# A change to a kernel

A Trainium2 kernel in Tile. Each change is traced through the code before it is run; then its result is given, and at the end why.

## The reference

~~~python
import math
import jax, jax.numpy as jnp
from jax import lax
import numpy as np
D_MODEL = 1024
BATCH = 1
SEQ = 2048
DEPTH = 1
MIX_WIDTH = D_MODEL
GLA_WIDTH = MIX_WIDTH // 2
GLA_HEADS = 4
GLA_DV = GLA_WIDTH // GLA_HEADS
GLA_DK = GLA_DV // 2
GLA_KEY_WIDTH = GLA_HEADS * GLA_DK
GATE_RANK = 16
GATE_TAU = 16.0
CHUNK = 64
FNET_WIDTH = MIX_WIDTH - GLA_WIDTH
FNET_GROUPS = 4
FNET_GDIM = FNET_WIDTH // FNET_GROUPS
LN_EPS = 1e-5
RMS_EPS = 1e-6
DEEPNORM_ALPHA = (2.0 * DEPTH) ** 0.25
DEEPNORM_BETA = (8.0 * DEPTH) ** -0.25
_SPLITS = [GLA_KEY_WIDTH,
           GLA_KEY_WIDTH,
           GLA_WIDTH,
           GATE_RANK,
           GATE_RANK,
           GLA_WIDTH,
           FNET_WIDTH,
           FNET_WIDTH]
IN_WIDTH = sum(_SPLITS)
_OFFSETS = list(np.cumsum(_SPLITS)[:-1])
kernel_name = "hybrid_gla_fnet_deepnorm_encoder"
def _gla_chunked(q, k, v, log_a):
    B, S, H, DK = q.shape
    DV = v.shape[-1]
    n = S // CHUNK
    def to_chunks(t):
        return t.reshape(B, n, CHUNK, H, t.shape[-1]).transpose(1, 0, 3, 2, 4)
    qc, kc, vc, gc = (to_chunks(t) for t in (q, k, v, log_a))
    bc = jnp.cumsum(gc, axis=3)
    mask = jnp.tril(jnp.ones((CHUNK, CHUNK), dtype=bool))[:, :, None]
    def step(state, inp):
        qi, ki, vi, bi = inp
        b_last = bi[:, :, -1:, :]
        diff = bi[:, :, :, None, :] - bi[:, :, None, :, :]
        decay = jnp.exp(jnp.where(mask, diff, -jnp.inf))
        scores = jnp.einsum('bhid,bhjd,bhijd->bhij', qi, ki, decay)
        o = (jnp.einsum('bhij,bhjv->bhiv', scores, vi)
             + jnp.einsum('bhid,bhdv->bhiv', qi * jnp.exp(bi), state))
        k_dec = ki * jnp.exp(b_last - bi)
        state = (jnp.exp(b_last)[:, :, 0, :, None] * state
                 + jnp.einsum('bhjd,bhjv->bhdv', k_dec, vi))
        return state, o
    state0 = jnp.zeros((B, H, DK, DV), jnp.float32)
    _, o = lax.scan(step, state0, (qc, kc, vc, bc))
    return o.transpose(1, 0, 3, 2, 4).reshape(B, S, H, DV)
def _layernorm(x, g, b):
    xf = x.astype(jnp.float32)
    mu = jnp.mean(xf, axis=-1, keepdims=True)
    var = jnp.mean(jnp.square(xf - mu), axis=-1, keepdims=True)
    y = (xf - mu) * lax.rsqrt(var + LN_EPS) * g.astype(jnp.float32) + b.astype(jnp.float32)
    return y.astype(x.dtype)
def setup_inputs(seed: int = 0) -> dict:
    key = jax.random.key(seed)
    ks = jax.random.split(key, 12)
    x = jax.random.normal(ks[0], (BATCH, SEQ, D_MODEL), jnp.float32)
    w_in = jax.random.normal(ks[1], (DEPTH, D_MODEL, IN_WIDTH), jnp.float32) * D_MODEL ** -0.5
    v0, v1 = 2 * GLA_KEY_WIDTH, 2 * GLA_KEY_WIDTH + GLA_WIDTH
    w_in = w_in.at[:, :, v0:v1].multiply(DEEPNORM_BETA)
    w_gate_up_fwd = jax.random.normal(ks[2], (DEPTH, GATE_RANK, GLA_KEY_WIDTH), jnp.float32) * GATE_RANK ** -0.5
    b_gate_fwd = jax.random.normal(ks[3], (DEPTH, GLA_KEY_WIDTH), jnp.float32) * 0.1
    w_gate_up_bwd = jax.random.normal(ks[4], (DEPTH, GATE_RANK, GLA_KEY_WIDTH), jnp.float32) * GATE_RANK ** -0.5
    b_gate_bwd = jax.random.normal(ks[5], (DEPTH, GLA_KEY_WIDTH), jnp.float32) * 0.1
    gla_norm_g = 1.0 + 0.02 * jax.random.normal(ks[6], (DEPTH, GLA_WIDTH), jnp.float32)
    w_fnet = jax.random.normal(ks[7], (DEPTH, FNET_GROUPS, FNET_GDIM, FNET_GDIM), jnp.float32) * FNET_GDIM ** -0.5
    w_out = jax.random.normal(ks[8], (DEPTH, MIX_WIDTH, D_MODEL), jnp.float32) * (MIX_WIDTH ** -0.5 * DEEPNORM_BETA)
    ln_g = 1.0 + 0.02 * jax.random.normal(ks[9], (DEPTH, D_MODEL), jnp.float32)
    ln_b = 0.02 * jax.random.normal(ks[10], (DEPTH, D_MODEL), jnp.float32)
    return {"x": x, "w_in": w_in, "w_gate_up_fwd": w_gate_up_fwd, "b_gate_fwd": b_gate_fwd,
            "w_gate_up_bwd": w_gate_up_bwd, "b_gate_bwd": b_gate_bwd, "gla_norm_g": gla_norm_g,
            "w_fnet": w_fnet, "w_out": w_out, "ln_g": ln_g, "ln_b": ln_b}
def reference(x, w_in, w_gate_up_fwd, b_gate_fwd, w_gate_up_bwd, b_gate_bwd, gla_norm_g,
              w_fnet, w_out, ln_g, ln_b):
    B, S, _ = x.shape
    f32 = jnp.float32
    for l in range(DEPTH):
        proj = jnp.einsum('bsd,de->bse', x, w_in[l])
        q, k, v, gf_lr, gb_lr, z_gla, u, z_fnet = jnp.split(proj, _OFFSETS, axis=-1)
        qh = (q.astype(f32) * (GLA_DK ** -0.5)).reshape(B, S, GLA_HEADS, GLA_DK)
        kh = k.astype(f32).reshape(B, S, GLA_HEADS, GLA_DK)
        vh = v.astype(f32).reshape(B, S, GLA_HEADS, GLA_DV)
        log_af = jax.nn.log_sigmoid(
            jnp.einsum('bsr,rk->bsk', gf_lr.astype(f32), w_gate_up_fwd[l].astype(f32))
            + b_gate_fwd[l].astype(f32)) / GATE_TAU
        log_ab = jax.nn.log_sigmoid(
            jnp.einsum('bsr,rk->bsk', gb_lr.astype(f32), w_gate_up_bwd[l].astype(f32))
            + b_gate_bwd[l].astype(f32)) / GATE_TAU
        log_af = log_af.reshape(B, S, GLA_HEADS, GLA_DK)
        log_ab = log_ab.reshape(B, S, GLA_HEADS, GLA_DK)
        o_fwd = _gla_chunked(qh, kh, vh, log_af)
        flip = lambda t: jnp.flip(t, axis=1)
        o_bwd = flip(_gla_chunked(flip(qh), flip(kh), flip(vh), flip(log_ab)))
        o = o_fwd + o_bwd
        o = o * lax.rsqrt(jnp.mean(jnp.square(o), axis=-1, keepdims=True) + RMS_EPS)
        o = o.reshape(B, S, GLA_WIDTH) * gla_norm_g[l].astype(f32)
        y_gla = o * jax.nn.silu(z_gla.astype(f32))
        ug = u.astype(f32).reshape(B, S, FNET_GROUPS, FNET_GDIM)
        uf = jnp.fft.fft2(ug, axes=(1, 3), norm='ortho').real.astype(f32)
        uf = jnp.einsum('bsgc,gcd->bsgd', uf, w_fnet[l].astype(f32)).reshape(B, S, FNET_WIDTH)
        y_fnet = uf * jax.nn.silu(z_fnet.astype(f32))
        mix = jnp.concatenate([y_gla, y_fnet], axis=-1).astype(x.dtype)
        y = jnp.einsum('bse,ed->bsd', mix, w_out[l])
        x = _layernorm(DEEPNORM_ALPHA * x + y, ln_g[l], ln_b[l])
    return x
_drawn_inputs = setup_inputs
def setup_inputs(seed=0):
    import zlib
    import numpy as np
    out = dict(_drawn_inputs(seed))
    spreads = {}
    factors = {'w_gate_up_fwd': 4.062,
     'b_gate_fwd': 8.0,
     'w_gate_up_bwd': 3.977,
     'b_gate_bwd': 8.0,
     'gla_norm_g': 8.0,
     'ln_g': 2.85,
     'ln_b': 2.921}
    for name, (base, spread) in spreads.items():
        noise = np.random.default_rng([zlib.crc32(name.encode()), seed]).standard_normal(out[name].shape)
        drawn = base * np.exp(spread * noise) if base else spread * noise
        out[name] = __import__('jax').numpy.asarray(drawn.astype(out[name].dtype))
    for name, factor in factors.items():
        out[name] = (out[name] * factor).astype(out[name].dtype)
    return out
~~~

## The kernel

This version passes the check below. Parts that the changes do not touch are left out, as marked.

~~~python
import math
from contextlib import ExitStack
import numpy as np
import concourse.bass as bass
import concourse.tile as tile
from concourse import mybir
F32 = mybir.dt.float32
F32R = mybir.dt.float32r
BF16 = mybir.dt.bfloat16
U8 = mybir.dt.uint8
I32 = mybir.dt.int32
AF = mybir.ActivationFunctionType
ALU = mybir.AluOpType
PSUM = bass.MemoryType.PSUM
DRAM = bass.MemoryType.DRAM
P = 128
SEQ = 2048
DM = 1024
KB = DM // P
BLK = 256
NBLK = SEQ // BLK
NCH = SEQ // P
H = 4
TAU = 16.0
ALPHA = 2.0 ** 0.25
LN_EPS = 1e-5
RMS_EPS64 = 64e-6
MID = 63
LIMIT = 28.0
CAP = math.exp(LIMIT + 1.0)
def f32(ap):
    return ap.bitcast(F32)
class Kern:
    def __init__(self, tc, ctx, a):
        self.tc, self.nc, self.ctx, self.a = tc, tc.nc, ctx, a
    def pool(self, name, bufs=1, space=None, ctx=None):
        kw = {} if space is None else {"space": space}
        return (ctx or self.ctx).enter_context(self.tc.tile_pool(name=name, bufs=bufs, **kw))
    def split(self, hi, lo, src, lo_eng=None, hi_eng=None):
        nc = self.nc
        if hi_eng is None:
            nc.scalar.copy(out=hi, in_=src)
        else:
            hi_eng.tensor_copy(out=hi, in_=src)
        (lo_eng or nc.vector).tensor_tensor(out=lo, in0=src, in1=f32(hi), op=ALU.subtract)
    def load_w(self, tag, src, nkb, cols, eng=None):
        nc = self.nc
        w = self.wpool.tile([P, 2, nkb, cols], F32R, name=tag + "_w", tag=tag)
        for k in range(nkb):
            for c in range(0, cols, 512):
                cs = slice(c, c + 512)
                raw = self.xpool.tile([P, 512], F32, name="wraw", tag="wraw", bufs=4)
                nc.sync.dma_start(out=raw, in_=src[:, k, cs])
                self.split(w[:, 0, k, cs], w[:, 1, k, cs], raw, eng, eng)
        return w
    def load_first(self):
        nc, a = self.nc, self.a
        w = self.wpool.tile([P, 2, KB, 512], F32R, name="wA_w", tag="wA")
        halves = []
        for hf in range(2):
            xr = self.xpool.tile([P, 4, BLK], F32, name="xraw", tag="xraw", bufs=2)
            t = self.xpool.tile([P, 2, 4, BLK], F32R, name="xhl", tag="xhl", bufs=4)
            halves.append(t)
            for k in range(4):
                kb = 4 * hf + k
                nc.sync.dma_start(out=xr[:, k], in_=a["xt"][0, :, kb, :])
                wr = self.xpool.tile([P, 512], F32, name="wraw", tag="wraw", bufs=4)
                nc.sync.dma_start(out=wr, in_=a["w_u"][:, kb, :])
                self.split(t[:, 0, k], t[:, 1, k], xr[:, k])
                self.split(w[:, 0, kb], w[:, 1, kb], wr)
        return halves, w
    def load_x(self, b, lo_eng=None):
        nc = self.nc
        halves = []
        for hf in range(2):
            raw = self.xpool.tile([P, 4, BLK], F32, name="xraw", tag="xraw", bufs=2)
            nc.sync.dma_start(out=raw, in_=self.a["xt"][b, :, 4 * hf:4 * hf + 4, :])
            t = self.xpool.tile([P, 2, 4, BLK], F32R, name="xhl", tag="xhl", bufs=4)
            self.split(t[:, 0], t[:, 1], raw, lo_eng)
            halves.append(t)
        return halves
    def proj_t(self, ps, xh, w, c0):
        for k in range(KB):
            x = xh[k // 4]
            for i, (s, m) in enumerate(((0, 0), (0, 1), (1, 0))):
                self.nc.tensor.matmul(ps, w[:, s, k, c0:c0 + P], x[:, m, k % 4, :],
                                      start=(k == 0 and i == 0), stop=(k == KB - 1 and i == 2))
    def proj_n(self, ps, xh, w, t, c0, cols, ks=range(KB)):
        for k in ks:
            x = xh[k // 4]
            for i, (s, m) in enumerate(((0, 0), (0, 1), (1, 0))):
                self.nc.tensor.matmul(ps, x[:, s, k % 4, t * P:(t + 1) * P], w[:, m, k, c0:c0 + cols],
                                      start=(k == 0 and i == 0), stop=(k == KB - 1 and i == 2))
    def ps(self, tag, shape, bufs):
        return self.psum.tile(shape, F32, name=tag, tag=tag, bufs=bufs)
    def mm(self, shape):
        return self.ps("mm", shape, 4)
    def pa(self, shape):
        return self.ps("pa", shape, 2)
    def pg(self, shape):
        return self.ps("pg", shape, 2)
    def run(self):
        nc, a = self.nc, self.a
        self.const = self.pool("const")
        self.dram = self.pool("scr", space=DRAM)
        self.psum = self.pool("psum", space=PSUM)
        d = self.dram
        self.u_d = [d.tile([P, 512], F32, name=f"u_d{n}") for n in range(NCH)]
        self.zf_d = [d.tile([P, 4, BLK], F32, name=f"zf_d{b}") for b in range(NBLK)]
        self.zg_d = [d.tile([P, 4, BLK], F32, name=f"zg_d{b}") for b in range(NBLK)]
        self.mf_d = d.tile([P, 4, SEQ], F32, name="mf_d")
        self.q_d = [d.tile([P, 4, BLK], F32, name=f"q_d{b}") for b in range(NBLK)]
        self.oi_d = [d.tile([P, 2, 512], F32, name=f"oi_d{b}") for b in range(NBLK)]
        with ExitStack() as ctx:
            self.open_main(ctx)
            with ExitStack() as fctx:
                self.fpool = self.pool("pf", ctx=fctx)
                self.phase1()
                self.phase2()
            self.phase3()
            self.phase4()
        self.general()
    def open_main(self, ctx):
        self.mctx = ctx
        self.wpool = self.pool("wts", ctx=ctx)
        self.xpool = self.pool("xs", ctx=ctx)
    def phase1(self):
        nc, a = self.nc, self.a
        with ExitStack() as ctx:
            st = self.pool("p1", ctx=ctx)
            x0, wu = self.load_first()
            self.gn = self.const.tile([P, 4], F32, name="gn")
            nc.sync.dma_start(out=self.gn, in_=a["gn"])
            wz = self.load_w("wB", a["w_zf"], KB, 512)
            for b in range(NBLK):
                xh = x0 if b == 0 else self.load_x(b)
                pu = [self.mm([P, 512]) for _ in range(2)]
                if b == 0:
                    for k in range(KB):
                        for t in range(2):
                            self.proj_n(pu[t], xh, wu, t, 0, 512, (k,))
                for t in range(2):
                    ps = pu[t]
                    if b > 0:
                        self.proj_n(ps, xh, wu, t, 0, 512)
                    us = st.tile([P, 512], F32, name="us", tag="us", bufs=3)
                    nc.vector.tensor_copy(out=us, in_=ps)
                    nc.sync.dma_start(out=self.u_d[2 * b + t], in_=us)
                zs = st.tile([P, 4, BLK], F32, name="zs", tag="zs", bufs=2)
                for c in range(4):
                    ps = self.mm([P, BLK])
                    self.proj_t(ps, xh, wz, c * P)
                    nc.scalar.activation(out=zs[:, c], in_=ps, func=AF.Silu)
                nc.sync.dma_start(out=self.zf_d[b], in_=zs)
                if b == 3:
                    self.wzg = self.load_w("wC", a["w_zg"], KB, 512)
                if b == 5:
                    ident = self.ident = self.const.tile([P, P], F32, name="ident")
                    nc.sync.dma_start(out=ident, in_=a["ident"])
                    mf = self.mf = self.const.tile([P, P], F32, name="mf")
                    nc.sync.dma_start(out=mf, in_=a["maskf"])
                    mb = self.mb = self.const.tile([P, 512], U8, name="mb")
                    nc.vector.tensor_scalar(out=mb.rearrange("p (h i) -> p h i", h=4),
                                            in0=mf.rearrange("p (o i) -> p o i", o=1).broadcast_to([P, 4, P]),
                                            scalar1=0.0, scalar2=None, op0=ALU.is_equal)
                    wgr = self.xpool.tile([97, 512], F32, name="wgr", tag="wraw", bufs=4)
                    wg = self.wg = self.const.tile([98, 512], F32R, name="wg")
                    wgl = self.xpool.tile([97, 512], F32R, name="wgl", tag="wraw", bufs=4)
                    nc.sync.dma_start(out=wgr, in_=a["wg"])
                    nc.scalar.copy(out=wg[0:97], in_=wgr)
                    nc.vector.tensor_tensor(out=wgl, in0=wgr, in1=f32(wg[0:97]), op=ALU.subtract)
                    nc.vector.tensor_copy(out=wg[64:96], in_=f32(wgl[64:96]))
                    wlo_d = self.dram.tile([1, 512], F32, name="wlo_d")
                    nc.sync.dma_start(out=wlo_d, in_=f32(wgl[96:97]))
                    nc.sync.dma_start(out=f32(wg[97:98]), in_=wlo_d)
                if b == 4:
                    cs = self.xpool.tile([P, 2, P], F32, name="cs", tag="wraw", bufs=4)
                    nc.sync.dma_start(out=cs, in_=a["cs"])
                    wf = self.xpool.tile([P, 512], F32, name="wf", tag="wraw", bufs=4)
                    nc.sync.dma_start(out=wf, in_=a["wf"])
                    wcs = self.wcs = self.fpool.tile([P, 2, 2, 512], F32R, name="wcs")
                    for i in range(2):
                        ps = self.pa([P, 512])
                        nc.tensor.matmul(ps, cs[:, i], wf, start=True, stop=True)
                        self.split(wcs[:, i, 0], wcs[:, i, 1], ps)
    def phase2(self):
        nc, a = self.nc, self.a
        with ExitStack() as ctx:
            fp = self.pool("p2", ctx=ctx)
            et = self.wpool.tile([P, 2, 9, 384], F32R, name="et", tag="wB")
            for k in range(9):
                raw = self.xpool.tile([P, 384], F32, name="eraw", tag="wraw", bufs=4)
                nc.sync.dma_start(out=raw, in_=a["etab"][:, k])
                self.split(et[:, 0, k], et[:, 1, k], raw)
            wcs = self.wcs
            def zg_block(b):
                xh = self.load_x(b, nc.gpsimd)
                for c in range(4):
                    zs = fp.tile([P, BLK], F32, name="zs2", tag="zs2", bufs=4)
                    ps = self.mm([P, BLK])
                    self.proj_t(ps, xh, self.wzg, c * P)
                    self.last_silu = nc.scalar.activation(out=zs, in_=ps, func=AF.Silu)
                    nc.scalar.activation(out=zs, in_=zs, func=AF.Copy, scale=self.gn[:, c:c + 1])
                    nc.sync.dma_start(out=self.zg_d[b][:, c], in_=zs)
                    yield
            fw = self.wpool.tile([P, 56, P], F32, name="fw", tag="wA")
            def fft(g, out):
                V = nc.vector
# ... lines 209 to 220 left out
                def stt(out, x, s, y, op=ALU.add):
                    V.scalar_tensor_tensor(out=out, in0=x, scalar=float(s), in1=y, op0=ALU.mult, op1=op)
                def tt(out, x, y, op):
                    V.tensor_tensor(out=out, in0=x, in1=y, op=op)
                ADD, SUB = ALU.add, ALU.subtract
                e, o = eo[:, 0:8], eo[:, 8:16]
                F, D = tm[:, 0:4], tm[:, 4:8]
                tt(F, e[:, 0:4], e[:, 4:8], ADD)
                tt(D, e[:, 0:4], e[:, 4:8], SUB)
                BR = lambda k: bb[:, k]
                BI = lambda k: bb[:, 8 + k]
# ... lines 232 to 243 left out
                A = tm[:, 0:3]
                B = tm[:, 3:6]
# ... lines 246 to 267 left out
                for i, (lo, st) in enumerate(((1, 1), (3, 1), (5, 1), (0, 7))):
                    t = fp.tile([P, 2, 4, P], F32R, name="bhl", tag="bhl", bufs=4)
# ... lines 270 to 277 left out
            def stage2(g, bt, ks):
                yhl = fp.tile([P, 2, 2, 256], F32R, name="yhl", tag="yhl", bufs=2)
# ... lines 280 to 296 left out
            def mixdown(g, ks, yhl, yv):
# ... lines 298 to 314 left out
                qs = fp.tile([P, 2, P], F32, name="qs", tag="qs")
# ... lines 316 to 320 left out
            def gate_f(g, yf):
                for b in range(NBLK):
                    zf = fp.tile([P, BLK], F32, name="zfl", tag="zfl", bufs=3)
                    nc.sync.dma_start(out=zf, in_=self.zf_d[b][:, g, :])
                    yb = yf[:, b * BLK:(b + 1) * BLK]
                    nc.gpsimd.tensor_tensor(out=yb, in0=yb, in1=zf, op=ALU.mult)
                    if b % 2:
                        bs = slice((b - 1) * BLK, (b + 1) * BLK)
                        nc.sync.dma_start(out=self.mf_d[:, g, bs], in_=yf[:, bs])
            def fnet_pe():
# ... lines 331 to 336 left out
                for g in range(4):
                    nb = []
                    nf = fft(g + 1, nb) if g < 3 else iter(())
                    yf = fp.tile([P, SEQ], F32, name="yf", tag="yf", bufs=2)
# ... lines 341 to 357 left out
            def zg_all():
                for b in range(NBLK):
                    yield from zg_block(b)
            ga, gb = zg_all(), fnet_pe()
            def wvg_load():
                w = self.wvg = self.wpool.tile([P, 2, KB, 544], F32R, name="wA_w", tag="wA")
                raws = []
                for k in range(KB + 4):
                    if k < KB:
                        raw = self.xpool.tile([P, 512], F32, name="wraw", tag="wraw", bufs=4)
                        nc.sync.dma_start(out=raw, in_=a["w_vg"][:, k, 0:512])
                        raws.append((raw, w[:, 0, k, 0:512], w[:, 1, k, 0:512]))
                    elif k == KB:
                        raw = self.xpool.tile([P, KB, 32], F32, name="wraw", tag="wraw", bufs=4)
# ... lines 372 to 392 left out
    def phase3(self):
        nc, a = self.nc, self.a
        V = nc.vector
        S = self.wpool.tile([P, NCH, 512], F32, name="S", tag="wC")
        self.S = S
        nc.gpsimd.memset(S[0:64, 0, :], 0.0)
        nc.gpsimd.memset(S[64:128, NCH - 1, :], 0.0)
        cmid = self.const.tile([P, NCH, 4], F32, name="cmid")
        cend = self.const.tile([P, NCH, 4], F32, name="cend")
        cst = self.const.tile([P, NCH, 4], F32, name="cst")
        alpha = self.const.tile([P, NCH, 4], F32, name="alpha")
# ... lines 404 to 410 left out
        with ExitStack() as ctx:
            gp = self.pool("p3", ctx=ctx)
            rst = gp.tile([P, 2, 512], BF16, name="rst")
# ... lines 414 to 417 left out
            one = gp.tile([P, 1], F32, name="one")
            nc.vector.memset(one, 1.0)
            def gate_evac(pg_, t, rn):
                sl = pg_[:, 240:272]
                nc.scalar.copy(out=rn[:, t, 0:32].bitcast(F32R), in_=sl)
                V.tensor_copy(out=rn[:, t, 64:96], in_=rn[:, t, 0:32])
                V.tensor_tensor(out=rn[:, t, 32:64].bitcast(F32R), in0=sl, in1=rn[:, t, 0:32], op=ALU.subtract)
            state = {}
            def pw_part(xh, t, blk):
                pw = self.mm([P, 272])
                self.proj_n(pw, xh, wvg, t, 272, 272)
                v = gp.tile([P, 512], F32, name="v", tag="v", bufs=4)
                blk["v"].append(v)
                gate_evac(pw, t, blk["rn"])
                nc.scalar.copy(out=v[:, 272:512], in_=pw[:, 0:240])
            def pv_part(xh, t, blk):
                pv = self.mm([P, 272])
                self.proj_n(pv, xh, wvg, t, 0, 272)
                nc.scalar.copy(out=blk["v"][t][:, 0:272], in_=pv)
            def gates(b, blk):
                rn = blk["rn"]
                tp = self.pg([P, 2, P])
                R = gp.tile([98, BLK], F32R, name="R", tag="R", bufs=1)
# ... lines 441 to 444 left out
                g = gp.tile([P, 4, BLK], F32, name="g", tag="g", bufs=2)
                zs = []
                for i in range(2):
                    z = self.pg([P, 2, BLK])
                    for h in range(2):
                        hh = 2 * i + h
                        nc.tensor.matmul(z[:, h], wg[:, hh * P:(hh + 1) * P], R, start=True, stop=True)
                    gi = g[:, 2 * i:2 * i + 2]
                    nc.scalar.activation(out=gi, in_=z, func=AF.Abs)
                    with self.tc.issue_after(self.preload.ins):
                        nc.scalar.activation(out=gi, in_=gi, func=AF.Exp, scale=-1.0)
                    nc.scalar.activation(out=gi, in_=gi, func=AF.Ln, bias=one, scale=1.0)
                    V.scalar_tensor_tensor(out=gi, in0=z, scalar=0.0, in1=gi, op0=ALU.min, op1=ALU.subtract)
                c = gp.tile([P, 4, BLK], F32, name="c", tag="c", bufs=2)
                g2 = g.rearrange("p h t -> p (h t)")
                c2 = c.rearrange("p h t -> p (h t)")
                r2 = rst.rearrange("p t s -> p (t s)")
                V.tensor_tensor_scan(out=c2[0:64], data0=r2[0:64], data1=g2[0:64], initial=0.0,
                                     op0=ALU.mult, op1=ALU.add)
                V.tensor_tensor_scan(out=c2[64:128, ::-1], data0=r2[64:128, ::-1], data1=g2[64:128, ::-1], initial=0.0,
                                     op0=ALU.mult, op1=ALU.add)
                c8 = c.rearrange("p h (t j) -> p (h t) j", j=P)
                g8 = g.rearrange("p h (t j) -> p (h t) j", j=P)
                V.tensor_tensor(out=g8, in0=c8, in1=c8[:, :, MID:MID + 1].broadcast_to([P, 8, P]), op=ALU.subtract)
                cv = c.rearrange("p h (t j) -> p t h j", j=P)
                gv = g.rearrange("p h (t j) -> p t h j", j=P)
                cs_ = slice(2 * b, 2 * b + 2)
                V.tensor_copy(out=cmid[:, cs_], in_=cv[:, :, :, MID])
                V.tensor_copy(out=cend[0:64, cs_], in_=gv[0:64, :, :, P - 1])
                V.tensor_copy(out=cend[64:128, cs_], in_=gv[64:128, :, :, 0])
                V.tensor_copy(out=cst[0:64, cs_], in_=gv[0:64, :, :, 0])
                V.tensor_copy(out=cst[64:128, cs_], in_=gv[64:128, :, :, P - 1])
                eq = c
                nc.scalar.activation(out=eq, in_=g, func=AF.Exp, scale=1.0 / TAU)
                nc.scalar.activation(out=g, in_=g, func=AF.Exp, scale=-1.0 / TAU)
                blk["eq"], blk["ek"] = eq, g
            def scaled(o, e, ps):
                for par in range(2):
                    for dr in range(2):
                        ds = slice(64 * dr, 64 * dr + 64)
                        V.scalar_tensor_tensor(out=o[ds, par::2], in0=e[ds, par::2], scalar=CAP,
                                               in1=ps[64 * par:64 * par + 64], op0=ALU.min, op1=ALU.mult)
                return o
            def qk(xh, c0):
                ps = self.mm([P, 2, BLK])
                for i in range(2):
                    self.proj_t(ps[:, i], xh, wqk, c0 + i * P)
                return ps
            def gla_a(b, t, blk):
                q, k = blk["q"], blk["k"]
                ts_ = slice(t * P, (t + 1) * P)
                af = self.pa([P, 4, P])
                ab = self.pa([P, 4, P])
                for h in range(4):
                    nc.tensor.matmul(af[:, h], k[0:64, h, ts_], q[0:64, h, ts_], start=True, stop=True)
                for h in range(4):
                    nc.tensor.matmul(ab[:, h], k[64:128, h, ts_], q[64:128, h, ts_], start=True, stop=True)
                kt = self.pg([P, 4, P])
                for h in range(4):
                    nc.tensor.transpose(kt[:, h], k[:, h, ts_], ident)
                at = gp.tile([P, 4, P], F32, name="at", tag="at", bufs=2)
                V.tensor_tensor(out=at, in0=af, in1=mf.rearrange("p (o i) -> p o i", o=1).broadcast_to([P, 4, P]), op=ALU.mult)
                V.copy_predicated(at.rearrange("p h i -> p (h i)"), mb, ab.rearrange("p h i -> p (h i)"))
                ks = gp.tile([P, 4, P], F32, name="ks", tag="ks", bufs=2)
                nc.scalar.copy(out=ks, in_=kt)
                blk["at"], blk["ks"] = at, ks
            def gla_b(b, t, blk):
                n = 2 * b + t
                at, ks, v = blk["at"], blk["ks"], blk["v"][t]
                up = self.pg([P, 512])
                for h in range(4):
                    nc.tensor.matmul(up[:, h * P:(h + 1) * P], ks[:, h], v[:, h * P:(h + 1) * P], start=True, stop=True)
                if n + 1 < NCH:
                    nc.scalar.copy(out=S[0:64, n + 1], in_=up[0:64])
                if n > 0:
                    nc.scalar.copy(out=S[64:128, n - 1], in_=up[64:128])
                op = self.pg([P, 512])
                for h in range(4):
                    nc.tensor.matmul(op[:, h * P:(h + 1) * P], v[:, h * P:(h + 1) * P], at[:, h], start=True, stop=True)
                nc.scalar.copy(out=blk["oi"][:, t], in_=op)
                if t == 1 and b < NBLK - 1:
                    nc.sync.dma_start(out=self.oi_d[b], in_=blk["oi"])
            def alphas(b):
                n0, n1 = 2 * b, 2 * b + 1
                lo = max(n0 - 1, 0)
                tf = gp.tile([P, 2, 4], F32, name="tf", tag="tf", bufs=2)
                m = n1 - lo
                V.tensor_tensor(out=tf[0:64, 0:m], in0=cend[0:64, lo:n1], in1=cmid[0:64, lo + 1:n1 + 1], op=ALU.add)
                V.tensor_tensor(out=tf[64:128, 0:m], in0=cend[64:128, lo + 1:n1 + 1], in1=cmid[64:128, lo:n1], op=ALU.add)
                nc.scalar.activation(out=alpha[0:64, lo:n1], in_=tf[0:64, 0:m], func=AF.Exp, scale=1.0 / TAU)
                nc.scalar.activation(out=alpha[64:128, lo + 1:n1 + 1], in_=tf[64:128, 0:m], func=AF.Exp, scale=1.0 / TAU)
            prev = None
            for b in range(NBLK):
                xh = self.load_x(b)
                rn = gp.tile([P, 2, 96], F32, name="rn", tag="rn", bufs=2)
                blk = {"v": [], "rn": rn}
                pw_part(xh, 0, blk)
                if prev:
                    gla_a(b - 1, 0, prev)
                pw_part(xh, 1, blk)
                if b == 0:
                    pv_part(xh, 0, blk)
                    pv_part(xh, 1, blk)
                gates(b, blk)
                alphas(b)
                if prev:
                    gla_b(b - 1, 0, prev)
                    gla_a(b - 1, 1, prev)
                qps = qk(xh, 0)
                blk["q"] = scaled(self.px.tile([P, 4, BLK], F32, name="qp", tag="qp", bufs=2), blk["eq"], qps)
                if prev:
                    gla_b(b - 1, 1, prev)
                    self.chain_f(2 * b - 2, 2 * b)
                if b > 0:
                    pv_part(xh, 0, blk)
                if b == NBLK - 1:
                    pv_part(xh, 1, blk)
                kps = qk(xh, 256)
                blk["k"] = scaled(gp.tile([P, 4, BLK], F32, name="kp", tag="kp"), blk["ek"], kps)
                blk["oi"] = self.px.tile([P, 2, 512], F32, name="oi", tag="oi", bufs=2)
                if b < NBLK - 1:
                    nc.sync.dma_start(out=self.q_d[b], in_=blk["q"])
                if 0 < b < NBLK - 1:
                    pv_part(xh, 1, blk)
                prev = blk
            b = NBLK
            self.p4_start(prev)
            for t in range(2):
                gla_a(b - 1, t, prev)
                gla_b(b - 1, t, prev)
                self.outp(self.head[NCH - 1 - t], [4, 5, 6, 7])
            self.chain_f(2 * b - 2, 2 * b)
            self.find_range(gp)
    def find_range(self, gp):
        V, nc = self.nc.vector, self.nc
        fl = gp.tile([P, NCH * 4], F32, name="fl")
        V.scalar_tensor_tensor(out=fl, in0=self.cend.rearrange("p n h -> p (n h)"), scalar=-1.0,
                               in1=self.cst.rearrange("p n h -> p (n h)"), op0=ALU.mult, op1=ALU.max)
        fm = gp.tile([P, 2], F32, name="fm")
        V.tensor_reduce(out=fm[:, 0:1], in_=fl, axis=mybir.AxisListType.X, op=ALU.max)
        V.tensor_scalar(out=fm[:, 1:2], in0=fm[:, 0:1], scalar1=LIMIT * TAU, scalar2=None, op0=ALU.is_gt)
        fs = self.pg([1, 1])
        one = gp.tile([P, 1], F32, name="fone")
        V.memset(one, 1.0)
        nc.tensor.matmul(fs, fm[:, 1:2], one, start=True, stop=True)
        self.flag = self.const.tile([1, 1], I32, name="flag")
        V.tensor_copy(out=self.flag, in_=fs)
    def p4_start(self, last=None):
        a = self.a
        self.blks = {}
        if last:
            self.blks[NBLK - 1] = {"qp": last["q"], "oi": last["oi"]}
        self.wof = self.load_w("wA", a["w_out"][:, 4:8], 4, 1024)
        self.p4_load(NBLK - 1)
        self.head = {n: self.p4_head(n) for n in (NCH - 1, NCH - 2)}
        self.wog = self.load_w("wB", a["w_out"][:, 0:4], 4, 1024)
    def p4_load(self, b):
        nc = self.nc
        d = self.blks.setdefault(b, {})
        mf = d["mf"] = self.xpool.tile([P, 4, BLK], F32, name="mf4", tag="xraw", bufs=2)
        nc.sync.dma_start(out=mf, in_=self.mf_d[:, :, b * BLK:(b + 1) * BLK])
        if "qp" not in d:
            d["qp"] = self.px.tile([P, 4, BLK], F32, name="qp4", tag="qp", bufs=2)
            nc.sync.dma_start(out=d["qp"], in_=self.q_d[b])
            d["oi"] = self.px.tile([P, 2, 512], F32, name="oi4", tag="oi", bufs=2)
            nc.sync.dma_start(out=d["oi"], in_=self.oi_d[b])
    def general(self):
        reg = self.nc.values_load(self.flag[0:1, 0:1], min_val=0, max_val=P)
        with self.tc.If(reg > 0):
            with ExitStack() as ctx:
                gp = self.pool("gen", ctx=ctx)
                for h in range(H):
                    self.general_head(gp, h)
            with ExitStack() as ctx:
                self.open_main(ctx)
                self.px = self.pool("px0", ctx=ctx)
                self.S = self.wpool.tile([P, NCH, 512], F32, name="S0", tag="wC")
                self.nc.vector.memset(self.S, 0.0)
                self.p4_start()
                self.phase4()
    def general_head(self, gp, h):
        nc, a = self.nc, self.a
        V = nc.vector
        wq = gp.tile([P, KB, 2, 64], F32, name="gwq", tag="gwq")
        wk = gp.tile([P, KB, 2, 64], F32, name="gwk", tag="gwk")
        wv = gp.tile([P, KB, P], F32, name="gwv", tag="gwv")
        wl = gp.tile([P, KB, 32], F32, name="gwl", tag="gwl")
        wz = gp.tile([33, P], F32, name="gwz", tag="gwz")
        for i in range(2):
            nc.sync.dma_start(out=wq[:, :, i], in_=a["w_qk"][:, :, h * 64:h * 64 + 64])
            nc.sync.dma_start(out=wk[:, :, i], in_=a["w_qk"][:, :, 256 + h * 64:256 + h * 64 + 64])
        nc.sync.dma_start(out=wv, in_=a["w_vg"][:, :, h * P:(h + 1) * P])
        nc.sync.dma_start(out=wl, in_=a["w_vg"][:, :, 512:544])
        nc.sync.dma_start(out=wz[0:32], in_=a["wg"][0:32, h * P:(h + 1) * P])
        nc.sync.dma_start(out=wz[32:33], in_=a["wg"][96:97, h * P:(h + 1) * P])
        one = gp.tile([P, 1], F32, name="gone", tag="gone")
        V.memset(one, 1.0)
        q, k, v, al = [gp.tile([P, SEQ], F32, name=f"g{c}", tag=f"g{c}") for c in "qkva"]
        lr = gp.tile([33, BLK], F32, name="glr", tag="glr")
        V.memset(lr[32:33], 1.0)
        for b in range(NBLK):
            bs = slice(b * BLK, (b + 1) * BLK)
            x = gp.tile([P, KB, BLK], F32, name="gx", tag="gx", bufs=2)
            nc.sync.dma_start(out=x, in_=a["xt"][b])
            for w, o in ((wq.rearrange("p k i d -> p k (i d)"), q), (wk.rearrange("p k i d -> p k (i d)"), k), (wv, v)):
                ps = self.mm([P, BLK])
                for kb in range(KB):
                    nc.tensor.matmul(ps, w[:, kb], x[:, kb], start=(kb == 0), stop=(kb == KB - 1))
                V.tensor_copy(out=o[:, bs], in_=ps)
            ps = self.mm([P, BLK])
            for kb in range(KB):
                nc.tensor.matmul(ps[0:32], wl[:, kb], x[:, kb], start=(kb == 0), stop=(kb == KB - 1))
            V.tensor_copy(out=lr[0:32], in_=ps[0:32])
            z = self.pg([P, BLK])
            nc.tensor.matmul(z, wz, lr, start=True, stop=True)
            g = gp.tile([P, BLK], F32, name="gg", tag="gg")
            nc.scalar.activation(out=g, in_=z, func=AF.Abs)
            nc.scalar.activation(out=g, in_=g, func=AF.Exp, scale=-1.0)
            nc.scalar.activation(out=g, in_=g, func=AF.Ln, bias=one, scale=1.0)
            V.scalar_tensor_tensor(out=g, in0=z, scalar=0.0, in1=g, op0=ALU.min, op1=ALU.subtract)
            nc.scalar.activation(out=al[:, bs], in_=g, func=AF.Exp, scale=1.0 / TAU)
        vd = self.dram.tile([P, SEQ], F32, name=f"vd{h}")
        od = self.dram.tile([P, SEQ], F32, name=f"od{h}")
        nc.sync.dma_start(out=vd, in_=v)
        with self.tc.For_i(0, P, 1) as i:
            s = gp.tile([P, SEQ], F32, name="gs", tag="gs")
            st = gp.tile([P, SEQ], F32, name="gst", tag="gst")
            row = gp.tile([1, SEQ], F32, name="grow", tag="grow")
            nc.sync.dma_start(out=s, in_=vd[bass.ds(i, 1), :].broadcast_to([P, SEQ]))
            V.tensor_tensor(out=s, in0=s, in1=k, op=ALU.mult)
            V.tensor_tensor_scan(out=st[0:64], data0=al[0:64], data1=s[0:64], initial=0.0, op0=ALU.mult, op1=ALU.add)
            V.tensor_tensor_scan(out=st[64:128, ::-1], data0=al[64:128, ::-1], data1=s[64:128, ::-1], initial=0.0,
                                 op0=ALU.mult, op1=ALU.add)
            V.tensor_tensor(out=st, in0=st, in1=q, op=ALU.mult)
            for c in range(4):
                cs = slice(c * 512, (c + 1) * 512)
                ps = self.mm([1, 512])
                nc.tensor.matmul(ps, one, st[:, cs], start=True, stop=True)
                V.tensor_copy(out=row[:, cs], in_=ps)
            nc.sync.dma_start(out=od[bass.ds(i, 1), :], in_=row)
        o = gp.tile([P, SEQ], F32, name="go", tag="gs")
        nc.sync.dma_start(out=o, in_=od)
        for n in range(NCH):
            nc.sync.dma_start(out=self.oi_d[n // 2][:, n % 2, h * P:(h + 1) * P], in_=o[:, n * P:(n + 1) * P])
    def chain_step(self, dst, src, n, dr):
        ds = slice(64 * dr, 64 * dr + 64)
        S = self.S
        E = self.nc.gpsimd
        E.tensor_tensor(out=S[ds, dst], in0=S[ds, dst], in1=S[ds, src], op=ALU.add)
        d3 = S[ds, dst].rearrange("p (h v) -> p h v", h=4)
        al = self.alpha[ds, n].rearrange("p (h o) -> p h o", o=1).broadcast_to([64, 4, P])
        E.tensor_tensor(out=d3, in0=d3, in1=al, op=ALU.mult)
    def chain_f(self, n0, n1):
        for n in range(max(n0 - 1, 0), min(n1 - 1, NCH - 1)):
            if n + 1 < NCH:
                self.chain_step(n + 1, n, n, 0)
    def p4_head(self, n):
        t = n % 2
        mix = self.xpool.tile([P, 2, 8, P], F32R, name="mix", tag="xhl", bufs=4)
        self.split(mix[:, 0, 4:8], mix[:, 1, 4:8], self.blks[n // 2]["mf"][:, :, t * P:(t + 1) * P])
        return {"mix": mix}
    def outp(self, c, ebs, halves=(0, 1)):
        nc = self.nc
        w = self.wof if ebs[0] >= 4 else self.wog
        if ebs[0] >= 4:
            c["y"] = [self.mm([P, 512]) for _ in range(2)]
        for hf in halves:
            y = c["y"][hf]
            for eb in ebs:
                for i, (s, m) in enumerate(((0, 0), (0, 1), (1, 0))):
                    nc.tensor.matmul(y, c["mix"][:, s, eb], w[:, m, eb % 4, hf * 512:hf * 512 + 512],
                                     start=(eb == 4 and i == 0), stop=(eb == 3 and i == 2))
    def phase4(self):
        nc, a = self.nc, self.a
        V = nc.vector
        with ExitStack() as ctx:
            p4 = self.pool("p4", ctx=ctx)
            lng = p4.tile([P, DM], F32, name="lng")
            lnb = p4.tile([P, DM], F32, name="lnb")
            nc.sync.dma_start(out=lng, in_=a["ln_g"].broadcast_to([P, DM]))
            nc.sync.dma_start(out=lnb, in_=a["ln_b"].broadcast_to([P, DM]))
            ones = p4.tile([P, P], F32R, name="ones")
            nc.vector.memset(f32(ones), 1.0 / P)
            e1 = p4.tile([P, 2], F32, name="e1")
            nc.vector.memset(e1[:, 0:1], RMS_EPS64)
            nc.vector.memset(e1[:, 1:2], LN_EPS)
            zgm = {}
            def prep(n):
                b, t = n // 2, n % 2
                ts_ = slice(t * P, (t + 1) * P)
                if t == 1 and b not in self.blks:
                    self.p4_load(b)
                d = self.blks[b]
                if "zg" not in d:
                    d["zg"] = p4.tile([P, 4, BLK], F32, name="zg4", tag="zg4", bufs=1)
                    nc.sync.dma_start(out=d["zg"], in_=self.zg_d[b])
                qp, oi, zg = d["qp"][:, :, ts_], d["oi"][:, t], d["zg"][:, :, ts_]
                c = self.head.pop(n, None) or self.p4_head(n)
                xr = p4.tile([P, DM], F32, name="xr", tag="xr", bufs=2)
                nc.sync.dma_start(out=xr, in_=a["x"][n * P:(n + 1) * P, :])
                if n < NCH - 1:
                    with ExitStack() as ia:
                        if n + 3 in zgm:
                            ia.enter_context(self.tc.issue_after(zgm[n + 3].ins))
                        self.chain_step(n, n + 1, n + 1, 1)
                ip = self.pa([P, 512])
                for h in range(4):
                    hs = slice(h * P, (h + 1) * P)
                    nc.tensor.matmul(ip[:, hs], self.S[:, n, hs], qp[:, h], start=True, stop=True)
                o = p4.tile([P, 512], F32, name="o4", tag="o4", bufs=2)
                V.tensor_tensor(out=o, in0=ip, in1=oi, op=ALU.add)
                sq = p4.tile([P, 512], F32, name="sq", tag="sq", bufs=2)
                nc.scalar.activation(out=sq, in_=o, func=AF.Square)
                shl = p4.tile([P, 2, 512], F32R, name="shl", tag="shl", bufs=1)
                self.split(shl[:, 0], shl[:, 1], sq)
                c.update(o=o, zg=zg, xr=xr, sq=sq, shl=shl, n=n)
                return c
            def norm(c):
                ms = self.pg([P, 512])
                nc.tensor.matmul(ms, ones, c["shl"][:, 0], start=True, stop=False)
                nc.tensor.matmul(ms, ones, c["shl"][:, 1], start=False, stop=True)
                rs, o, zg, mix = c["sq"], c["o"], c["zg"], c["mix"]
                nc.scalar.activation(out=rs, in_=ms, func=AF.Ln, bias=e1[:, 0:1], scale=1.0)
                nc.scalar.activation(out=rs, in_=rs, func=AF.Exp, scale=-0.5)
                V.tensor_tensor(out=o, in0=o, in1=rs, op=ALU.mult)
                o3 = o.rearrange("p (h j) -> p h j", h=4)
                zgm[c["n"]] = nc.gpsimd.tensor_tensor(out=zg, in0=o3, in1=zg, op=ALU.mult)
                self.split(mix[:, 0, 0:4], mix[:, 1, 0:4], zg)
            def finish(n, c):
                xr = c["xr"]
                r = p4.tile([P, DM], F32, name="r", tag="r", bufs=2)
                st = p4.tile([P, 2, 6], F32, name="st", tag="st", bufs=2)
                for hf, y in enumerate(c["y"]):
                    hs = slice(hf * 512, hf * 512 + 512)
                    V.scalar_tensor_tensor(out=r[:, hs], in0=xr[:, hs], scalar=ALPHA, in1=y, op0=ALU.mult, op1=ALU.add)
                    V.bn_stats(out=st[:, hf], in_=r[:, hs])
                mv = p4.tile([P, 4], F32, name="mv", tag="mv", bufs=2)
                V.bn_aggr(out=mv[:, 0:2], in_=st)
                nc.scalar.activation(out=mv[:, 2:3], in_=mv[:, 1:2], func=AF.Ln, bias=e1[:, 1:2], scale=1.0)
                nc.scalar.activation(out=mv[:, 2:3], in_=mv[:, 2:3], func=AF.Exp, scale=-0.5)
                V.scalar_tensor_tensor(out=mv[:, 3:4], in0=mv[:, 0:1], scalar=-1.0, in1=mv[:, 2:3], op0=ALU.mult, op1=ALU.mult)
                if n == 0:
                    for hf in range(2):
                        hs = slice(hf * 512, hf * 512 + 512)
                        V.scalar_tensor_tensor(out=r[:, hs], in0=r[:, hs], scalar=mv[:, 0:1], in1=lng[:, hs],
                                               op0=ALU.subtract, op1=ALU.mult)
                        V.scalar_tensor_tensor(out=r[:, hs], in0=r[:, hs], scalar=mv[:, 2:3], in1=lnb[:, hs],
                                               op0=ALU.mult, op1=ALU.add)
                        nc.sync.dma_start(out=a["out"][n * P:(n + 1) * P, hs], in_=r[:, hs])
                    return
                nc.scalar.activation(out=r, in_=r, func=AF.Identity, bias=mv[:, 3:4], scale=mv[:, 2:3])
                V.tensor_tensor(out=r, in0=r, in1=lng, op=ALU.mult)
                nc.gpsimd.tensor_tensor(out=r, in0=r, in1=lnb, op=ALU.add)
                nc.sync.dma_start(out=a["out"][n * P:(n + 1) * P, :], in_=r)
# ... lines 799 to 813 left out
def _layout(inp):
# ... lines 815 to 817 left out
    d["x"] = np.ascontiguousarray(x)
    d["xt"] = np.ascontiguousarray(x.reshape(NBLK, BLK, KB, P).transpose(0, 3, 2, 1))
    w = f("w_in")[0].reshape(KB, P, 2592).transpose(1, 0, 2)
    cut = lambda lo, hi: np.ascontiguousarray(w[:, :, lo:hi])
# ... lines 822 to 844 left out
def kernel(**inputs):
# ... lines 846 to 849 left out
    for name, arr in _layout(inputs).items():
        key = f"in_{name}_dram"
        arrays[key] = arr
        aps[name] = nc.dram_tensor(key, arr.shape, mybir.dt.from_np(arr.dtype), kind="ExternalInput").ap()
    aps["out"] = nc.dram_tensor("out_0_dram", (SEQ, DM), F32, kind="ExternalOutput").ap()
# ... lines 855 to 860 left out
~~~

## The check

Each version is built for the chip and then run in the instruction-level simulator with its race detector on. The run must end, and the outputs must be finite and agree with the reference within bounds. A version can fail by a data race, a semaphore race, a deadlock, NaN or inf, wrong values, a read of memory that it has not written, or a refusal by the build. The simulator fills memory that was never written with NaN and refuses most reads of bytes that still belong to an earlier tile. Tile gives a tile its slot at its first write; tiles of one tag take their slots in the order in which the code first writes them, while other ready work may be reordered; a deadlock over slots is found when the kernel is built.

## Change 1, to the kernel above

~~~diff
--- before.py
+++ after.py
@@ -26,7 +26,7 @@
 LN_EPS = 1e-5
 RMS_EPS64 = 64e-6
 MID = 63
-LIMIT = 28.0
+LIMIT = 0.5
 CAP = math.exp(LIMIT + 1.0)
 def f32(ap):
     return ap.bitcast(F32)
~~~

### Trace

1. The diff has one hunk: `LIMIT = 28.0` becomes `LIMIT = 0.5`. `CAP = math.exp(LIMIT + 1.0)` falls from e^29 to e^1.5 ≈ 4.48. The uses are the immediate `scalar=CAP` in `scaled`, feeding the `qp` and `kp` tiles, and `scalar1=LIMIT * TAU` in `find_range`, which goes from 448 to 8. No tag, shape, bank or semaphore is named in the hunk.

2. CAP. `V.scalar_tensor_tensor(out=o[ds, par::2], in0=e[ds, par::2], scalar=CAP, in1=ps[...], op0=ALU.min, op1=ALU.mult)` is unchanged in form: one PSUM tensor, one SBUF tensor and an immediate. It now clips factors exp(±g/16) above 4.48, that is, exponents above 1.5. Does this clip real data? Each gate pre-activation has a spread near 4, so log-sigmoid averages about -1.9 per token. From `MID` = 63 to a chunk end is 64 tokens, so the sum is near -120 and /16 gives about 7.5. The clip bites, and the first-pass `at`, `up` and `oi` are finite but wrong. They matter only if nothing overwrites the result.

3. Flag. `fl` is max(-cend, cst), about 120 on typical partitions and never near 8 everywhere. `op0=ALU.is_gt` against 8 puts 1.0 in `fm[:, 1:2]`. The ones-matmul counts the partitions, and `V.tensor_copy(out=self.flag, in_=fs)` stores an integer of at most 128. `values_load(... min_val=0, max_val=P)` admits 128. So `with self.tc.If(reg > 0)` is now taken, where the 448 threshold presumably left it untaken.

4. Does `general_head` rebuild `oi_d`? Per head, q, k and v cover b = 0, 3 and 7 through `o[:, bs]`, and al through `al[:, bs]`. `lr[0:32]` and `lr[32:33]` are both written before `z`. `For_i(0, P, 1)` writes `od` rows 0, 64 and 127, and `row` is filled in four 512-column pieces. `s` and `st` are fully written by the DMA and by the two scans on halves 0:64 and 64:128. The last loop writes `self.oi_d[n // 2][:, n % 2, h * P:(h + 1) * P]` for n = 0..15, so all eight `oi_d` tiles are complete after h = 3, `oi_d[7]` included. The direct scan needs no CAP. Unscaled q is matched by `RMS_EPS64`. The arithmetic holds.

5. Second tail. `self.S` is memset to 0 in full. `self.p4_start()` has `last=None`, so `self.blks = {}`, and `p4_load(7)` finds no `"qp"`. It then issues `nc.sync.dma_start(out=d["qp"], in_=self.q_d[b])` with b = 7. Who writes `q_d[7]`? The only printed writer is in phase3: `if b < NBLK - 1: nc.sync.dma_start(out=self.q_d[b], in_=blk["q"])`. At b = 0 it writes `q_d[0]`, at b = 3 `q_d[3]`, at b = 6 `q_d[6]`. At b = 7 the test 7 < 7 is false.

6. In the first pass this gap is covered by `self.blks[NBLK - 1] = {"qp": last["q"], "oi": last["oi"]}`, so `q_d[7]` is never read. In the second pass it is read as 128×4×256 fp32 that no printed line has written, under a branch now taken.

7. Could zero state hide it? `prep(15)` runs `nc.tensor.matmul(ip[:, hs], self.S[:, n, hs], qp[:, h], ...)` with S zero, but 0 times NaN is NaN. It would pass through `o`, `sq` and the normalisation to rows 1792–2047 of the output. Zero S neutralises only finite q, so blocks 0–6 are safe although their stored q is clipped.

8. Other places. `chain_step(n, n + 1, n + 1, 1)` adds zeros and multiplies by `alpha[64:128, n + 1]`; for n + 1 = 1..15 these entries are filled by `alphas`. `mf_d` and `zg_d` come from phase 2 and do not depend on LIMIT. Tags wA, wB, wC, qp and oi are opened anew by `open_main` and `px0`, and sizes do not depend on LIMIT. The second writes of `a["out"]` follow four loops; by default each back edge drains and barriers all engines. No new operand form appears.

9. Lines 404–410 and 414–417 of phase3 and 799–813 of phase4 are left out; a store to `q_d[7]` there cannot be seen and is not assumed.

10. Weighing: the clipped first pass should be replaced by the fallback, so wrong values are not the leading risk. The load of `q_d[7]` precedes every result of the second tail on every schedule, and on the printed lines its bytes were never written. The forecast is a read of unwritten memory, with NaN in the last block's output as its visible consequence if the load itself is tolerated.

Verdict before the run: it reads memory that it has not written, or goes out of bounds (chance of passing: 30 in 100).

### Result

The version produced NaN or inf.

~~~text
NonfiniteError: q_d7_103 has 131072 nan elements, 100%
~~~

## Trying a fix

Steps 5 and 6 found it: `q_d7_103` is `self.q_d[7]`, and 131072 nan elements, 100%, is 128 × 4 × 256, the whole tile. The store guard must go, because the fallback taken under `LIMIT = 0.5` reloads block 7; `oi_d[7]` already gets its data from `general_head`.

~~~diff
--- before.py
+++ after.py
@@ -563,6 +563,5 @@
                 blk["k"] = scaled(gp.tile([P, 4, BLK], F32, name="kp", tag="kp"), blk["ek"], kps)
                 blk["oi"] = self.px.tile([P, 2, 512], F32, name="oi", tag="oi", bufs=2)
-                if b < NBLK - 1:
-                    nc.sync.dma_start(out=self.q_d[b], in_=blk["q"])
+                nc.sync.dma_start(out=self.q_d[b], in_=blk["q"])
                 if 0 < b < NBLK - 1:
                     pv_part(xh, 1, blk)
~~~

All eight `q_d` tiles are now stored before the branch. Block 7's q is finite, since `scaled` caps its factor, and the zeroed `S` cancels its values. The extra DMA only reads `blk["q"]`, so no tile or slot is added, and Tile orders the slot's next write after it. The remaining risk is the fallback: its scans, the `For_i` loops or the repeated tail may hide a second fault. That seems less likely than a pass. Chance of passing: 86 in 100.

The patched version passed the check.

The pass confirms that storing block 7's q closes the fault and that the fallback, run to its end, agrees with the reference; it was not run on a chip. The patch cures it, keeps `LIMIT = 0.5`, and gives up only the saving of one store. "The store guard must go" is too strong: finite values put into `self.q_d[7]` inside the branch, before `self.p4_start()`, would also do, as `self.S` is zero there.

## Why change 1 failed

The deciding rule comes from the code and the stated NaN fill: a scratch tensor must be written before it is read. With `LIMIT = 28.0` the same lines stood behind a branch that the passing run left untaken, since it would have met the same NaN had it been taken, and the first pass took block 7's q from SBUF.

On a chip (not run) finite leftover bytes would be multiplied by zero and do no harm, while NaN or inf patterns would spoil rows 1792–2047; the contents are not settled.

The trace in hindsight. Steps 5 and 6 decided it, and both hold. The failing result settles that the fallback is entered, which steps 2 and 3 rested on an estimate of the gate sums, and that no left-out line stored `q_d[7]` before that load, the doubt of step 9. The message stops at the tile itself, so step 7's spread to the last block's output was not observed. The patched version, with the clip still at e^1.5, passed, which bears out step 4's claim that `general_head` rebuilds `oi_d` rightly.

To carry over. When a changed threshold makes a fallback branch run, list every scratch tensor the branch loads and check that each block has a writer, above all the last block that the main path hands over in SBUF.
